# A change to a kernel

A Trainium2 kernel in raw Bass. Each change is traced through the code before it is run; then its result is given, and at the end why.

## The inputs

From the reference program:

~~~python
D_MODEL = 1024
BATCH = 1
SEQ = 128
DEPTH = 2
DEC_BATCH = 1
DEC_SEQ = 256
PAST_LEN = 128
GRID_W = 64
BLOCK_Q = 128
ROPE_BASE = 10000.0
EPS = 1e-6
N_BRANCH = 4
BRANCH_WIDTH = D_MODEL // 2
A_HEAD_DIM = 64
A_HEADS = BRANCH_WIDTH // A_HEAD_DIM
A_KV_HEADS = 2
B_GROUPS = 4
B_GROUP_DIM = BRANCH_WIDTH // B_GROUPS
B_CHUNK = 128
C_HEADS = 4
C_HEAD_DIM = BRANCH_WIDTH // C_HEADS
C_CHUNK = 128
D_HEADS = 4
D_VDIM = BRANCH_WIDTH // D_HEADS
D_HALF_DIM = D_VDIM // 2
PEER_HEADS = 8
PEER_NKEYS = 128
PEER_EXPERTS = PEER_NKEYS * PEER_NKEYS
PEER_QDIM = 256
PEER_TOPK = 16
PEER_BLOCK = 128
ALPHA = (2 * DEPTH) ** 0.25
BETA = (8 * DEPTH) ** -0.25
IN_WIDTH = sum(IN_SPLITS)
IN_SPLIT_POINTS = tuple(int(p) for p in np.cumsum(IN_SPLITS)[:-1])
kernel_name = 'hybrid_flow_backbone_step'
F32 = jnp.float32
~~~

The reference program's inputs, by name, type and shape:

~~~text
x_prompt: float32 [1, 128, 1024]
x_sample: float32 [1, 256, 1024]
cache_a_k: float32 [1, 2, 128, 2, 64]
cache_a_v: float32 [1, 2, 128, 2, 64]
cache_d_k: float32 [1, 2, 128, 4, 2, 64]
cache_d_v: float32 [1, 2, 128, 4, 128]
state_c_C: float32 [1, 2, 2, 4, 128, 128]
state_c_n: float32 [1, 2, 2, 4, 128]
state_c_m: float32 [1, 2, 2, 4]
c: float32 [1, 1024]
c_ctx: float32 [1024]
w_mod: float32 [2, 1024, 6144]
b_mod: float32 [2, 6144]
w_in: float32 [2, 1024, 9488]
attn_qk_gain: float32 [2, 2, 64]
gmlp_ws: float32 [2, 4, 128, 128]
gmlp_b: float32 [2, 4, 128]
mlstm_gate_bias: float32 [2, 2, 2, 4]
mlstm_gn: float32 [2, 4, 128]
diff_lambda: float32 [2, 4, 64]
diff_gn: float32 [2, 4, 128]
w_branch: float32 [2, 4, 512, 1024]
w_out: float32 [2, 1024, 1024]
ln_g: float32 [2, 2, 1024]
ln_b: float32 [2, 2, 1024]
peer_wq: float32 [2, 1024, 2048]
peer_keys: float32 [2, 8, 2, 128, 128]
peer_u: float32 [2, 16384, 1024]
peer_v: float32 [2, 16384, 1024]
~~~

## The kernel

This version passes the check below. Parts that the changes do not touch are left out, as marked.

~~~python
import math
from contextlib import ExitStack
import concourse.bass as bass
from concourse import mybir
DM = 1024
DEPTH = 2
P = 128
TILES = 3
T = TILES * P
KC = DM // P
BW = DM // 2
AH, AG, AD = 8, 2, 64
CH, CD = 4, 128
DH, DD, DV = 4, 64, 128
# ... lines 15 to 17 left out
PH, PKEYS, PTOP, PQ = 8, 128, 16, 128
EXPERTS = PKEYS * PKEYS
PICKS = PH * PTOP
# ... lines 21 to 44 left out
MERGE_ORDER = (0, 3, 1, 2)
MERGES = [(n, j) for n in MERGE_ORDER for j in range(KC)]
GAP = 2
C_FILL = [MERGES[GAP * g:GAP * (g + 1)] for g in range(2 * len(C_UNITS))]
LAST_MERGES = MERGES[GAP * 2 * len(C_UNITS):]
# ... lines 50 to 58 stand in the diff
    return out
def tensor_jobs():
    out = mod_jobs(0)
    for l in range(DEPTH):
        out += [("xT", l, t, hf) for t in range(TILES) for hf in range(2)]
# ... lines 64 to 66 left out
        for i in range(len(A_UNITS) + LAG_V):
# ... lines 68 to 71 left out
            if i >= LAG_V and (i - LAG_V) % AH == 0:
                out.append(("oA", l, (i - LAG_V) // AH))
# ... lines 74 to 107 left out
        out += [("out", l, hf, t) for hf in range(2) for t in range(TILES)]
        for t in range(TILES):
            out += [("x2T", l, t, 0), ("x2T", l, t, 1)]
        for t in range(TILES):
# ... lines 112 to 122 stand in the diff
    for j in jobs:
        if j[0] in HELD:
            b = HELD[j[0]][held % 2]
# ... lines 126 to 131 left out
    return out
N_PARAMS = 16
# ... lines 134 to 140 stand in the diff
            out += [(("wg", l, n, 0), ("gate", l, n, 3)), (("wb", l, n), ("br", l, n, 7)),
                    (("wg", l, n, 1), ("gate", l, n, 7))]
        out += [(("out", l, hf), ("out", l, hf, TILES - 1)) for hf in range(2)]
# ... lines 144 to 150 stand in the diff
          mlstm_gn, diff_lambda, diff_gn, w_branch, w_out, ln_g, ln_b, peer_wq, peer_keys, peer_u,
          peer_v, consts, y_prompt, y_sample, new_a_k, new_a_v, new_d_k, new_d_v, new_c_C, new_c_n,
          new_c_m):
    f32, u32 = mybir.dt.float32, mybir.dt.uint32
    ALU, ACT, X = mybir.AluOpType, mybir.ActivationFunctionType, mybir.AxisListType.X
    ctx = ExitStack()
    with ctx:
# ... lines 158 to 160 left out
        def sem(name):
            if name not in named:
                named[name] = ctx.enter_context(nc.semaphore(name))
            return named[name]
        x = sb("x", TILES * DM).rearrange("p (t d) -> p t d", t=TILES)
        hT = sb("hT", KC * T).rearrange("p (c t) -> p c t", c=KC)
        ring = sb("ring", RING * SLOT_W).rearrange("p (s n) -> p s n", s=RING)
        work = sb("work", 3076)
        cst = sb("cst", 1024 + 32)
        pars = sb("pars", 1180)
        states = sb("states", 2 * 2 * CH * (CD + 1))
# ... lines 172 to 197 left out
        merged = arena[:, d_at:d_at + KC * T].rearrange("p (c t) -> p c t", c=KC)
# ... lines 199 to 204 left out
        qTp = take(16 * T).rearrange("p (b t) -> p b t", b=16)
        keysT = take(16 * P).rearrange("p (b k) -> p b k", b=16)
        S = take(16 * PKEYS).rearrange("p (b k) -> p b k", b=16)
        cand = take(2048)
# ... lines 209 to 214 stand in the diff
        diag = work[:, 0:512].rearrange("p (h s) -> p h s", h=CH)
        kws = diag
        Mx = work[:, 512:1024].rearrange("p (h s) -> p h s", h=CH)
        Wc = work[:, 1024:1536].rearrange("p (h s) -> p h s", h=CH)
        WT = work[:, 1536:2048].rearrange("p (h s) -> p h s", h=CH)
        ND = work[:, 2048:2048 + CH * (CD + 1)].rearrange("p (h e) -> p h e", h=CH)
        tmp = work[:, 2564:2564 + 512]
        kd_flat = kTD.rearrange("p g k -> p (g k)")
        sg = kd_flat[:, 0:2 * T].rearrange("p (s k) -> p s k", s=2)
# ... lines 224 to 230 stand in the diff
        rope_cs = cst[:, 768:1024].rearrange("p (a t d) -> p a t d", a=2, t=2)
        iota16 = cst[:, 1024:1040]
# ... lines 233 to 242 left out
        c_state = states[:, 0:2 * SW].rearrange("p (a h e) -> p a h e", a=2, h=CH)
        c_new = states[:, 2 * SW:4 * SW].rearrange("p (a h e) -> p a h e", a=2, h=CH)
        modcol = small[:, 0:128].rearrange("p (l a c n) -> p l a c n", l=DEPTH, a=4, c=KC)
        silu_c = small[:, 128:144].rearrange("p (c n) -> p c n", c=KC)
# ... lines 247 to 264 left out
        idx_slot = sb("idx_slot", 2 * SLOTS, u32).rearrange("p (a s) -> p a s", a=2)
# ... lines 266 to 269 left out
        tops = states[:, 0:256].rearrange("p (b k) -> p b k", b=16)
        ixs_u = states[:, 256:512].bitcast(u32).rearrange("p (b k) -> p b k", b=16)
        ixs_f = states[:, 512:768].rearrange("p (b k) -> p b k", b=16)
        best = states[:, 768:896].rearrange("p (h k) -> p h k", h=PH)
        pos = states[:, 896:1024].bitcast(u32).rearrange("p (h k) -> p h k", h=PH)
        pos_p = states[:, 1024:1152].bitcast(u32).rearrange("p (h k) -> p h k", h=PH)
# ... lines 276 to 284 stand in the diff
        turn = turns(jobs)
        filled = [sem(f"bank{i}_filled") for i in range(8)]
        emptied = [sem(f"bank{i}_emptied") for i in range(8)]
        loads = weight_loads()
        load_at = {key: i for i, (key, _) in enumerate(loads)}
        slot_loaded = [sem(f"weights{i}_loaded") for i in range(RING)]
        def wait_filled(eng, *job):
            b, k = turn[job]
            eng.wait_ge(filled[b], k + 1)
            return bank[b]
        def wait_emptied(eng, *job):
            b, k = turn[job]
            eng.wait_ge(emptied[b], k + 1)
        def empties(eng, ins, *job):
            b, k = turn[job]
            ins.then_inc(emptied[b], 1)
            eng.wait_ge(emptied[b], k + 1)
        def slot(eng, *key):
            i = load_at[key]
            if eng is not None:
                eng.wait_ge(slot_loaded[i % RING], 16 * (i // RING + 1))
            return ring[:, i % RING, :]
        def n_of(l, t):
            return l * TILES + t
        block = ctx.enter_context(nc.Block())
        @block.sync
        def _(sp):
# ... lines 312 to 314 left out
            def load(key):
                i = load_at[key]
                if i >= RING:
                    wait_filled(sp, *loads[i - RING][1])
                dst = ring[:, i % RING, :]
                kind, l = key[0], key[1]
# ... lines 321 to 330 stand in the diff
                    _, s, w = BLOCKS[key[2]]
                    sp.dma_start(dst[:, 0:KC * w].rearrange("p (c n) -> p c n", c=KC),
                                 w_in[l, :, s:s + w].rearrange("(c p) n -> p c n", p=P))\
                      .then_inc(slot_loaded[i % RING], 16)
                    return
                elif kind == "wg":
                    s = C_GATES + key[2] * DM + key[3] * 512
                    src = w_in[l, :, s:s + 512]
                elif kind == "wb":
                    sp.dma_start(dst.rearrange("p (c n) -> p c n", c=4),
                                 w_branch[l, key[2]].rearrange("(c p) n -> p c n", p=P))\
                      .then_inc(slot_loaded[i % RING], 16)
                    return
                elif kind == "out":
                    src = w_out[l, :, key[2] * 512:(key[2] + 1) * 512]
                elif kind == "q":
                    src = peer_wq[l, :, key[2] * 512:(key[2] + 1) * 512]
                else:
                    sp.dma_start(dst[:, 0:16 * PQ].rearrange("p (b d) -> p b d", b=16),
                                 peer_keys[l].rearrange("h a k d -> k (h a) d")).then_inc(slot_loaded[i % RING], 16)
                    return
                sp.dma_start(dst.rearrange("p (c n) -> p c n", c=KC), src.rearrange("(c p) n -> p c n", p=P))\
                  .then_inc(slot_loaded[i % RING], 16)
# ... lines 354 to 360 stand in the diff
                    load(("proj", l, b))
                if l:
                    sp.wait_ge(sem("x_final"), n_of(l - 1, TILES - 1) + 1)
                pl = sem("params_loaded")
                sp.dma_start(gains, attn_qk_gain[l].rearrange("a d -> (a d)").partition_broadcast(P)).then_inc(pl, 16)
                sp.dma_start(cg_bias, mlstm_gate_bias[l].rearrange("a b h -> (a b h)").partition_broadcast(P)).then_inc(pl, 16)
                sp.dma_start(lam_v, diff_lambda[l].rearrange("a d -> (a d)").partition_broadcast(P)
                             .rearrange("p (a b d) -> p a b d", a=2, b=2)).then_inc(pl, 16)
                sp.dma_start(gn, mlstm_gn[l].rearrange("h d -> (h d)").partition_broadcast(P)).then_inc(pl, 16)
                sp.dma_start(dgn, diff_gn[l].rearrange("h d -> (h d)").partition_broadcast(P)).then_inc(pl, 16)
# ... lines 371 to 375 left out
                sp.dma_start(m_lat.rearrange("p a h -> p (a h)"),
                             state_c_m[0, l].rearrange("a h -> (a h)").partition_broadcast(P)).then_inc(pl, 16)
# ... lines 378 to 383 left out
                for b in range(RING, len(BLOCKS)):
                    load(("proj", l, b))
                for n in MERGE_ORDER:
                    load(("wg", l, n, 0))
# ... lines 388 to 394 stand in the diff
                sp.dma_start(gl1[:, 2, :], ln_g[l, 0].partition_broadcast(P)).then_inc(g1, 16)
                sp.dma_start(gl1[:, 3, :], ln_b[l, 0].partition_broadcast(P)).then_inc(g1, 16)
                for hf in range(2):
                    load(("out", l, hf))
# ... lines 399 to 415 stand in the diff
                sp.wait_ge(sem("x_final"), n_of(DEPTH - 1, t) + 1)
                sp.dma_start(y_sample[0, (t - 1) * P:t * P, :], x[:, t, :]).then_inc(sem("y_stored"), 16)
            sp.wait_ge(sem("y_stored"), 48)
        @block.tensor
        def _(pe):
            at = [0]
            def begin(*job):
                assert jobs[at[0]] == job, (jobs[at[0]], job)
                at[0] += 1
                b, k = turn[job]
                if k:
                    pe.wait_ge(emptied[b], k)
                return bank[b]
            def done(ins, *job):
                ins.then_inc(filled[turn[job][0]], 1)
            def transposes(job, srcs):
                out = begin(*job)
# ... lines 433 to 444 stand in the diff
                        wait_emptied(pe, "mod", l, j)
                        for i in range(4):
                            last = pe.matmul(out[:, 2 * i:2 * i + 2], m_stage[:, j % 2, i * P:(i + 1) * P],
                                             ident[0:2, 0:2], start=True, stop=True)
                        done(last, "mcol", l, j)
            pe.wait_ge(sem("consts_loaded"), 16)
            pe.wait_ge(sem("silu_ready"), 1)
            modulation(0)
            for l in range(DEPTH):
                if l == 0:
                    pe.wait_ge(sem("x_loaded"), 32)
                for t in range(TILES):
                    if l:
                        pe.wait_ge(sem("x_final"), n_of(l - 1, t) + 1)
                    for hf in range(2):
                        transposes(("xT", l, t, hf), [x[:, t, (4 * hf + i) * P:(4 * hf + i + 1) * P] for i in range(4)])
# ... lines 461 to 494 left out
                for t in range(TILES):
                    pe.wait_ge(sem("qa_ready"), n_of(l, t) + 1)
# ... lines 497 to 505 left out
                for i in range(n_a + LAG_V):
                    if i < n_a:
                        t, h = A_UNITS[i]
                        k0, nk = KEY_SLOTS[t][0] * P, len(KEY_SLOTS[t]) * P
                        half = slice(64 * (h % 2), 64 * (h % 2) + 64)
# ... lines 511 to 532 left out
                for t in range(TILES):
                    pe.wait_ge(sem("qd_ready"), n_of(l, t) + 1)
# ... lines 535 to 542 left out
                for i in range(n_d + LAG_V):
                    if i < n_d:
                        t, h = D_UNITS[i]
                        k0, nk = KEY_SLOTS[t][0] * P, len(KEY_SLOTS[t]) * P
                        for j in range(2):
                            half = slice(64 * j, 64 * j + 64)
# ... lines 549 to 572 left out
                for t in range(TILES):
                    pe.wait_ge(sem("vn_ready"), n_of(l, t) + 1)
# ... lines 575 to 657 left out
                for t in range(TILES):
                    pe.wait_ge(sem("x_mid"), n_of(l, t) + 1)
                    for hf in range(2):
                        transposes(("x2T", l, t, hf), [x[:, t, (4 * hf + i) * P:(4 * hf + i + 1) * P] for i in range(4)])
                for t in range(TILES):
                    for hf in range(2):
                        wait_emptied(pe, "x2T", l, t, hf)
                        transposes(("h2", l, t, hf), [hT[:, 4 * hf + i, t * P:(t + 1) * P] for i in range(4)])
                for j in range(2 * PH):
                    wq = slot(pe, "q", l, j // 4).rearrange("p (c n) -> p c n", c=KC)
                    out = begin("q", l, j)
                    for k in range(KC):
                        last = pe.matmul(out[:, 0:T], wq[:, k, (j % 4) * P:(j % 4 + 1) * P], hT[:, k, :],
                                         start=k == 0, stop=k == KC - 1)
# ... lines 672 to 677 left out
                for j in range(2 * PH):
                    wait_emptied(pe, "q", l, j)
                for t in range(TILES):
                    for i in range(4):
                        out = begin("sc", l, t, i)
                        for k in range(4):
# ... lines 684 to 691 stand in the diff
            steps = [0]
            def step(ins):
                ins.then_inc(sem("act_steps"), 1)
                steps[0] += 1
                act.wait_ge(sem("act_steps"), steps[0])
            def copy_out(job, dst, width=512, scale=None):
                src = wait_filled(act, *job)[:, 0:width]
                if len(dst.shape) == 3:
                    src = src.rearrange("p (a b) -> p a b", a=dst.shape[1])
                if scale is None:
# ... lines 702 to 709 stand in the diff
                    job = ("proj", l, b, t)
                    if name == "cg":
                        copy_out(job, cg[:, t, :], 16)
                    elif name == "ck":
                        copy_out(job, ck[:, t, :], 512, CD ** -0.5)
                    elif name == "cv":
                        copy_out(job, cv[:, t, :, 0:CD])
                    elif name == "co":
                        src = wait_filled(act, *job)
                        empties(act, act.activation(co[:, t, :], src, ACT.Sigmoid), *job)
                    else:
                        copy_out(job, {"aq": aq, "akv": akv, "dq": dq, "dk": dk, "dv": dv, "bu": bu,
                                       "bv": bv, "cq": cq}[name][:, t, :], w)
                def merge(n, j):
# ... lines 724 to 727 left out
                    empties(act, act.activation(sg[:, j % 2, :], src[:, 0:T], ACT.Sigmoid), "gate", l, n, j)
# ... lines 729 to 731 left out
                copy_out(("wsT", l), wsT)
                for t in range(TILES):
                    copy_out(("qTA", l, t), qTA[:, :, t * P:(t + 1) * P])
                for s in range(4):
                    copy_out(("kTA", l, s), kTA[:, :, s * P:(s + 1) * P], 256)
                n_a = len(A_UNITS)
                for i in range(n_a):
                    t, h = A_UNITS[i]
                    nk = len(KEY_SLOTS[t]) * P
                    if i >= 6:
                        wait_filled(act, "pTA", l, i - 6)
                    act.wait_ge(sem("a_negmax"), l * n_a + i + 1)
                    src = wait_filled(act, "sA", l, i)
                    step(act.activation(pr[:, i % 6, 0:nk], src[:, 0:nk], ACT.Exp, bias=negm[:, i:i + 1],
                                        scale=AD ** -0.5, accum_out=sums[:, i:i + 1]))
                    act.sem_inc(emptied[turn["sA", l, i][0]], 1)
# ... lines 748 to 752 left out
                for t in range(TILES):
                    copy_out(("qTD", l, t), qTD[:, :, t * P:(t + 1) * P])
# ... lines 755 to 760 left out
                for i in range(n_d + LAG_T):
                    if i < n_d:
# ... lines 763 to 768 left out
                        for j in range(2):
                            act.wait_ge(sem("d_negmax"), 2 * (l * n_d + i) + j + 1)
                            src = wait_filled(act, "sD", l, i, j)
                            step(act.activation(pr[:, (2 * i + j) % 6, 0:nk], src[:, 0:nk], ACT.Exp,
                                                bias=negm[:, 2 * i + j:2 * i + j + 1], scale=DD ** -0.5,
                                                accum_out=sums[:, 2 * i + j:2 * i + j + 1]))
                            act.sem_inc(emptied[turn["sD", l, i, j][0]], 1)
# ... lines 776 to 802 left out
                for u, (t, a) in enumerate(C_UNITS):
# ... lines 804 to 818 left out
                    for p2 in range(2):
                        src = wait_filled(act, "num", l, u, p2).rearrange("p (h e) -> p h e", h=2)[:, :, 0:CD + 1]
                        empties(act, act.copy(ND[:, 2 * p2:2 * p2 + 2, :], src), "num", l, u, p2)
                    for n, j in C_FILL[2 * u + 1]:
                        merge(n, j)
                for t in range(TILES):
                    copy_out(("yT", l, 2, t), yT[2][:, :, t * P:(t + 1) * P])
# ... lines 826 to 828 left out
                for t in range(TILES):
                    for hf in range(2):
                        copy_out(("h2", l, t, hf), h2[:, t, hf * 512:(hf + 1) * 512])
                for j in range(2 * PH):
                    copy_out(("q", l, j), qTp[:, j, :], T)
                for i in range(4):
# ... lines 835 to 847 stand in the diff
        @block.vector
        def _(v):
            steps = [0]
            def step(ins):
                ins.then_inc(sem("vec_steps"), 1)
                steps[0] += 1
                v.wait_ge(sem("vec_steps"), steps[0])
# ... lines 855 to 859 left out
            def bc(ap, shape, axis):
                return ap.unsqueeze(axis).to_broadcast(shape)
            def rope(src, n, t):
# ... lines 863 to 870 left out
                step(v.tensor_tensor(s3, s3, bc(rope_cs[:, 0, t, :], [P, n, 64], 1), ALU.mult))
                step(v.tensor_tensor(src, src, tmp[:, 0:n * 64], ALU.add))
            def rms_heads(src, n, d):
                s3 = src.rearrange("p (n d) -> p n d", n=n)
                step(v.tensor_tensor(tmp[:, 0:n * d], src, src, ALU.mult))
                step(v.tensor_reduce(ms[:, 0:n], tmp[:, 0:n * d].rearrange("p (n d) -> p n d", n=n), X, ALU.add))
                step(v.tensor_scalar(ms[:, 0:n], ms[:, 0:n], 1.0 / d, EPS, ALU.mult, ALU.add))
                inv_sqrt(n)
                step(v.tensor_tensor(s3, s3, bc(rs[:, 0:n], [P, n, d], 2), ALU.mult))
            def modulate(job, l, t, hf, which):
                src = wait_filled(v, *job)
                cond = 0 if t == 0 else 1
                for i in range(4):
                    k = 4 * hf + i
                    last = v.tensor_scalar(hT[:, k, t * P:(t + 1) * P], src[:, i * P:(i + 1) * P],
# ... lines 886 to 909 stand in the diff
                step(last)
                step(v.bn_aggr(aggr[:, 0, :], stats[:, 0:2, :].rearrange("p a s -> p (a s)")))
                step(v.tensor_scalar(ms[:, 0:1], aggr[:, 0, 1:2], EPS, None, ALU.add))
                inv_sqrt(1)
                step(v.tensor_scalar(xt, xt, aggr[:, 0, 0:1], rs[:, 0:1], ALU.subtract, ALU.mult))
                step(v.tensor_tensor(xt, xt, lg, ALU.mult))
                step(v.tensor_tensor(xt, xt, lb, ALU.add))
            v.memset(small[:, 468:472], 0.0)
# ... lines 918 to 924 stand in the diff
                    for hf in range(2):
                        modulate(("xT", l, t, hf), l, t, hf, 0)
# ... lines 927 to 930 left out
                step(v.tensor_reduce(lam_e, tmp[:, 0:128].rearrange("p (a d) -> p a d", a=2), X, ALU.add))
                v.sem_inc(sem("lam_sums"), 1)
                for t in range(TILES):
# ... lines 934 to 936 left out
                    step(v.tensor_tensor(q3, q3, bc(gains[:, 0, :], [P, AH, AD], 1), ALU.mult))
# ... lines 938 to 1018 left out
                        empties(v, v.tensor_copy(yD[:, t, :], bank[turn["oD", l, t][0]]), "oD", l, t)
# ... lines 1020 to 1066 left out
                def merge(n, j):
                    wait_emptied(v, "gate", l, n, j)
                    src = wait_filled(v, "br", l, n, j)[:, 0:T]
                    dst = merged[:, j, :] if n == MERGE_ORDER[0] else prod
# ... lines 1071 to 1080 left out
                for u, (t, a) in enumerate(C_UNITS):
# ... lines 1082 to 1097 left out
                    if u in C_UPDATES:
                        dst = m_lat[:, a, :] if t else m_out[:, a, :]
# ... lines 1100 to 1173 left out
                for hf in range(2):
                    cols = slice(hf * 512, (hf + 1) * 512)
                    for t in range(TILES):
                        src = wait_filled(v, "out", l, hf, t)
                        empties(v, v.tensor_tensor(z, src, gl1[:, 0 if t == 0 else 1, cols], ALU.mult),
                                "out", l, hf, t)
                        step(v.scalar_tensor_tensor(out=x[:, t, cols], in0=x[:, t, cols], scalar=ALPHA, in1=z,
                                                    op0=ALU.mult, op1=ALU.add))
                        v.sem_inc(sem("x_mixed"), 1)
                for t in range(TILES):
                    layer_norm(x[:, t, :], gl1[:, 2, :], gl1[:, 3, :])
                    v.sem_inc(sem("x_mid"), 1)
                for t in range(TILES):
# ... lines 1187 to 1193 stand in the diff
                    r3 = rep.rearrange("p (b k) -> p b k", b=16)
                    for b in range(16):
                        last = v.max(tops[:, b, 0:8], S[:, b, :])
                    step(last)
                    for b in range(16):
                        v.max_index(ixs_u[:, b, 0:8], tops[:, b, 0:8], S[:, b, :])
                        last = v.match_replace(r3[:, b, :], tops[:, b, 0:8], S[:, b, :], -3.0e38)
                    step(last)
                    v.sem_inc(sem("scores_used"), 1)
# ... lines 1203 to 1225 left out
                    for h in range(PH):
                        last = v.max_index(pos[:, h, 8:16], best[:, h, 8:16], q3[:, h, :])
                    step(last)
                    r4 = rep.rearrange("p (h a b) -> p h a b", h=PH, a=PTOP)
                    x4 = ixs_f.rearrange("p (h a) k -> p h a k", a=2)
                    for a, dst in ((0, e_a), (1, e_b)):
# ... lines 1232 to 1236 left out
                        step(v.tensor_tensor(r4, bc(pos_f, [P, PH, PTOP, PTOP], 3),
                                             iota16.unsqueeze(1).unsqueeze(1).to_broadcast([P, PH, PTOP, PTOP]),
                                             ALU.is_equal))
# ... lines 1240 to 1246 stand in the diff
                    v.sem_inc(sem("gate_args"), 1)
                    v.wait_ge(sem("gate_exps"), n + 1)
# ... lines 1249 to 1254 stand in the diff
                    with v.Fori(0, ROUNDS // 2) as k:
                        for half in range(2):
                            c8 = k * 2 + half
                            for j in range(SLOTS):
                                v.wait_ge(sem(f"row{j}_loaded"), (c8 + (2 * n * ROUNDS + 1)) * 16)
                                v.tensor_tensor_reduce(out=rows[:, j, :], in0=rows[:, j, :], in1=h2[:, t, :],
                                                       scale=1.0, scalar=0.0, op0=ALU.mult, op1=ALU.add,
                                                       accum_out=dots[:, half, j:j + 1])\
                                 .then_inc(sem("rows_free"), 1)
                            v.wait_ge(sem("rows_free"), c8 * SLOTS + (used0 + 2 * SLOTS))
                            v.tensor_copy(act_a[:, bass.ds(c8 * SLOTS, SLOTS)], dots[:, half, :])\
# ... lines 1266 to 1275 stand in the diff
                             .then_inc(sem("coefs_ready"), 1)
                            v.wait_ge(sem("coefs_ready"), c8 + (n * ROUNDS + 1))
                            for j in range(SLOTS):
                                v.wait_ge(sem(f"row{j}_loaded"), (c8 + (2 * n * ROUNDS + ROUNDS + 1)) * 16)
                                v.scalar_tensor_tensor(out=acc, in0=rows[:, j, :], scalar=coefs[:, half, j:j + 1],
                                                       in1=acc, op0=ALU.mult, op1=ALU.add)\
                                 .then_inc(sem("rows_free"), 1)
                                v.wait_ge(sem("rows_free"), c8 * SLOTS + (used0 + PICKS + SLOTS + j + 1))
                    v.wait_ge(sem("gl2_loaded"), 16 * (4 * l + (3 if t == 0 else 4)))
                    step(v.tensor_tensor(acc, acc, gl2[:, 0, :], ALU.mult))
                    step(v.scalar_tensor_tensor(out=x[:, t, :], in0=x[:, t, :], scalar=ALPHA, in1=acc,
# ... lines 1287 to 1294 stand in the diff
            def powers(count):
                for _ in range(count):
# ... lines 1297 to 1314 stand in the diff
                wait_emptied(g, "proj", l, BLK["akv"], 0)
                kv = sem("kv_stored")
# ... lines 1317 to 1322 left out
                powers(2 * TILES)
# ... lines 1324 to 1328 left out
                with nc.allow_non_contiguous_dma("one column of the states"):
                    for a in range(2):
                        g.dma_start(new_c_n[0, l, a].rearrange("h d -> d h"), c_new[:, a, :, CD]).then_inc(st, 16)
                g.dma_start(new_c_m[0, l].rearrange("a h -> (a h)").unsqueeze(0),
                            m_out[0:1].rearrange("p a h -> p (a h)")).then_inc(st, 16)
                powers(TILES)
                powers(TILES)
                for t in range(TILES):
                    n = n_of(l, t)
                    g.wait_ge(sem("idx_ready"), n + 1)
# ... lines 1339 to 1362 stand in the diff
        "state_c_m", "c", "c_ctx", "w_mod", "b_mod", "w_in", "attn_qk_gain", "gmlp_ws", "gmlp_b",
        "mlstm_gate_bias", "mlstm_gn", "diff_lambda", "diff_gn", "w_branch", "w_out", "ln_g", "ln_b",
        "peer_wq", "peer_keys", "peer_u", "peer_v"]
_OUTS = [(1, P, DM), (1, 2 * P, DM), (1, DEPTH, P, AG, AD), (1, DEPTH, P, AG, AD), (1, DEPTH, P, DH, 2, DD),
         (1, DEPTH, P, DH, DV), (1, DEPTH, 2, CH, CD, CD), (1, DEPTH, 2, CH, CD), (1, DEPTH, 2, CH)]
# ... lines 1368 to 1406 left out
~~~

## The check

Each version is built for the chip and then run in the instruction-level simulator with its race detector on. The run must end, and the outputs must be finite and agree with the reference within bounds. A version can fail by a data race, a semaphore race, a deadlock, NaN or inf, wrong values, a read of memory that it has not written, or a refusal by the build. The simulator fills memory that was never written with NaN and refuses most reads of bytes that still belong to an earlier tile.

## Change 1, to the kernel above

~~~diff
--- before.py
+++ after.py
@@ -50,9 +50,13 @@
 assert [n for n, _ in LAST_MERGES] == [2] * KC
 SLOTS = 8
 ROUNDS = PICKS // SLOTS
-def mod_jobs(l):
+MODS = 12
+EARLY_MODS = 4
+PE_ROUNDS = 4
+PE_PICKS = PE_ROUNDS * SLOTS
+def mod_jobs(l, first=0, last=MODS):
     out = []
-    for j in range(12):
+    for j in range(first, last):
         out.append(("mod", l, j))
         if j // 2 in (0, 1, 3, 4):
             out.append(("mcol", l, j))
@@ -112,11 +116,16 @@
             out += [("h2", l, t, 0), ("h2", l, t, 1)]
         out += [("q", l, j) for j in range(2 * PH)]
         out += [("kT", l, i) for i in range(4)]
-        out += [("sc", l, t, i) for t in range(TILES) for i in range(4)]
+        out += [("sc", l, 0, i) for i in range(4)]
         if l + 1 < DEPTH:
-            out += mod_jobs(l + 1)
+            out += mod_jobs(l + 1, 0, EARLY_MODS)
+        out += [("sc", l, 1, i) for i in range(4)]
+        if l + 1 < DEPTH:
+            out += mod_jobs(l + 1, EARLY_MODS)
+        out += [("sc", l, 2, i) for i in range(4)]
+        out += [("vsum", l, t, hf) for t in range(TILES - 1) for hf in range(2)]
     return out
-HELD = {"oA": (6, 7), "oD": (6, 7)}
+HELD = {"oA": (6, 7), "oD": (6, 7), "vsum": (6, 7)}
 BANKS = 6
 def turns(jobs):
     used, out, i, held = [0] * 8, {}, 0, 0
@@ -134,7 +143,7 @@
 RING = 3
 SLOT_W = KC * 512
 def weight_loads():
-    out = [(("mod", 0, j), ("mod", 0, j)) for j in range(12)]
+    out = [(("mod", 0, j), ("mod", 0, j)) for j in range(MODS)]
     for l in range(DEPTH):
         out += [(("proj", l, b), ("proj", l, b, TILES - 1)) for b in range(len(BLOCKS))]
         for n in MERGE_ORDER:
@@ -144,7 +153,7 @@
         out += [(("q", l, c), ("q", l, 4 * c + 3)) for c in range(4)]
         out += [(("keys", l), ("kT", l, 3))]
         if l + 1 < DEPTH:
-            out += [(("mod", l + 1, j), ("mod", l + 1, j)) for j in range(12)]
+            out += [(("mod", l + 1, j), ("mod", l + 1, j)) for j in range(MODS)]
     return out
 def build(nc, x_prompt, x_sample, cache_a_k, cache_a_v, cache_d_k, cache_d_v, state_c_C, state_c_n,
           state_c_m, c, c_ctx, w_mod, b_mod, w_in, attn_qk_gain, gmlp_ws, gmlp_b, mlstm_gate_bias,
@@ -209,6 +218,7 @@
         rep = take(2048)
         rows = take(SLOTS * DM).rearrange("p (s d) -> p s d", s=SLOTS)
         acc = take(DM)
+        spread_w = qTp.rearrange("p b t -> p (b t)")[:, 0:PE_PICKS * P].rearrange("p (k q) -> p k q", k=PE_PICKS)
         gl2 = hT.rearrange("p c t -> p (c t)").rearrange("p (a d) -> p a d", a=3)
         pr = work[:, 0:6 * 384].rearrange("p (s k) -> p s k", s=6)
         pt = work[:, 6 * 384:8 * 384].rearrange("p (s k) -> p s k", s=2)
@@ -224,7 +234,7 @@
         prod = kd_flat[:, 2 * T:3 * T]
         z = work[:, 0:512]
         m_stage = work[0:2, 0:1024].rearrange("p (s n) -> p s n", s=2)
-        b_stage = work[0:2, 1024:2048].rearrange("p (s n) -> p s n", s=2)
+        b_stage = work[0:1, 1024:2048].rearrange("p (s n) -> p s n", s=2)
         ident, ones = cst[:, 0:128], cst[:, 128:256]
         tri = cst[:, 256:512].rearrange("p (a t) -> p a t", a=2)
         negmask = cst[:, 512:768].rearrange("p (a t) -> p a t", a=2)
@@ -276,9 +286,9 @@
         pos_f = states[:, 1152:1280].rearrange("p (h k) -> p h k", h=PH)
         e_a = states[:, 1280:1408].rearrange("p (h k) -> p h k", h=PH)
         e_b = states[:, 1408:1536].rearrange("p (h k) -> p h k", h=PH)
-        idx = states[:, 1536:1664].bitcast(u32)
-        act_a = states[:, 1664:1792]
-        coef = states[:, 1792:1920]
+        idx = states[:, 1536:1792].bitcast(u32).rearrange("p (a k) -> p a k", a=2)
+        act_a = states[:, 1792:1920]
+        coef = states[:, 1920:2048]
         bank = [ctx.enter_context(nc.psum_tensor(f"bank{i}", [P, 512], f32))[:, :] for i in range(8)]
         mod_dram = nc.dram_tensor("mod_rows", (DEPTH, 2, 6 * DM), f32, kind="Internal").ap()
         jobs = tensor_jobs()
@@ -321,10 +331,10 @@
                 if kind == "mod":
                     j = key[2]
                     if j >= 2 or l:
-                        wait_emptied(sp, "mod", *((l, j - 2) if j >= 2 else (l - 1, 10 + j)))
+                        wait_filled(sp, "mod", *((l, j - 2) if j >= 2 else (l - 1, MODS - 2 + j)))
                     if l and j == 0:
                         sp.wait_ge(sem("x_mixed"), 2 * TILES * l)
-                    sp.dma_start(b_stage[:, j % 2, :], b_mod[l, j * 512:(j + 1) * 512].partition_broadcast(2))\
+                    sp.dma_start(b_stage[:, j % 2, :], b_mod[l, j * 512:(j + 1) * 512].unsqueeze(0))\
                       .then_inc(sem(f"b_mod{j % 2}_loaded"), 16)
                     src = w_mod[l, :, j * 512:(j + 1) * 512]
                 elif kind == "proj":
@@ -354,7 +364,7 @@
             with nc.allow_non_contiguous_dma("columns of small vectors"):
                 sp.dma_start(cond_raw[:, :, 0], c_ctx.rearrange("(c p) -> p c", p=P)).then_inc(sem("cond_loaded"), 16)
                 sp.dma_start(cond_raw[:, :, 1], c[0].rearrange("(c p) -> p c", p=P)).then_inc(sem("cond_loaded"), 16)
-            for j in range(12):
+            for j in range(MODS):
                 load(("mod", 0, j))
             for l in range(DEPTH):
                 for b in range(RING):
@@ -388,7 +398,8 @@
                     load(("wb", l, n))
                     load(("wg", l, n, 1))
                 wait_filled(sp, "yT", l, 2, TILES - 1)
-                sp.wait_ge(sem("mod_stored"), 16 * 12 * (l + 1))
+                for i in range(2):
+                    sp.wait_ge(sem(f"mod_stored{i}"), 16 * MODS // 2 * (l + 1))
                 g1 = sem("gl1_loaded")
                 for n in range(2):
                     sp.dma_start(gl1[:, n, :], mod_dram[l, n, 2 * DM:3 * DM].partition_broadcast(P)).then_inc(g1, 16)
@@ -399,17 +410,20 @@
                 for k in range(4):
                     load(("q", l, k))
                 load(("keys", l))
+                if l + 1 < DEPTH:
+                    for j in range(RING):
+                        load(("mod", l + 1, j))
                 wait_filled(sp, "q", l, 2 * PH - 1)
                 wait_filled(sp, "h2", l, TILES - 1, 1)
                 g2 = sem("gl2_loaded")
                 sp.dma_start(gl2[:, 0, :], mod_dram[l, 0, 5 * DM:6 * DM].partition_broadcast(P)).then_inc(g2, 16)
                 sp.dma_start(gl2[:, 1, :], ln_g[l, 1].partition_broadcast(P)).then_inc(g2, 16)
                 sp.dma_start(gl2[:, 2, :], ln_b[l, 1].partition_broadcast(P)).then_inc(g2, 16)
+                if l + 1 < DEPTH:
+                    for j in range(RING, MODS):
+                        load(("mod", l + 1, j))
                 sp.wait_ge(sem("x_final"), n_of(l, 0) + 1)
                 sp.dma_start(gl2[:, 0, :], mod_dram[l, 1, 5 * DM:6 * DM].partition_broadcast(P)).then_inc(g2, 16)
-                if l + 1 < DEPTH:
-                    for j in range(12):
-                        load(("mod", l + 1, j))
             sp.wait_ge(sem("x_final"), n_of(DEPTH - 1, 0) + 1)
             sp.dma_start(y_prompt[0], x[:, 0, :]).then_inc(sem("y_stored"), 16)
             for t in (1, 2):
@@ -433,12 +447,14 @@
                 for i, s in enumerate(srcs):
                     last = pe.transpose(out[:, i * P:(i + 1) * P], s, ident)
                 done(last, *job)
-            def modulation(l):
-                for j in range(12):
+            def modulation(l, first=0, last_j=MODS):
+                for j in range(first, last_j):
                     out = begin("mod", l, j)
+                    pe.wait_ge(sem(f"b_mod{j % 2}_loaded"), 16 * (MODS // 2 * l + j // 2 + 1))
+                    pe.matmul(out[0:2, :], ones[0:1, 0:2], b_stage[:, j % 2, :], start=True, stop=False)
                     w = slot(pe, "mod", l, j).rearrange("p (c n) -> p c n", c=KC)
                     for k in range(KC):
-                        last = pe.matmul(out[0:2, :], silu_c[:, k, :], w[:, k, :], start=k == 0, stop=k == KC - 1)
+                        last = pe.matmul(out[0:2, :], silu_c[:, k, :], w[:, k, :], start=False, stop=k == KC - 1)
                     done(last, "mod", l, j)
                     if j // 2 in (0, 1, 3, 4):
                         out = begin("mcol", l, j)
@@ -684,8 +700,23 @@
                             last = pe.matmul(out[:, k * P:(k + 1) * P], qTp[:, 4 * i + k, t * P:(t + 1) * P],
                                              keysT[:, 4 * i + k, :], start=True, stop=True)
                         done(last, "sc", l, t, i)
-                if l + 1 < DEPTH:
-                    modulation(l + 1)
+                    if l + 1 < DEPTH and t < 2:
+                        modulation(l + 1, *((0, EARLY_MODS) if t == 0 else (EARLY_MODS, MODS)))
+                for t in range(TILES - 1):
+                    n = n_of(l, t)
+                    out = [begin("vsum", l, t, hf) for hf in range(2)]
+                    pe.wait_ge(sem("weights_spread"), l * (TILES - 1) + t + 1)
+                    for c8 in range(PE_ROUNDS):
+                        for j in range(SLOTS):
+                            i = c8 * SLOTS + j
+                            pe.wait_ge(sem(f"row{j}_loaded"), (2 * n * ROUNDS + ROUNDS + c8 + 1) * 16)
+                            for hf in range(2):
+                                last = pe.matmul(out[hf], spread_w[:, i, :], rows[:, j, hf * 512:(hf + 1) * 512],
+                                                 start=i == 0, stop=i == PE_PICKS - 1)
+                            last.then_inc(sem("rows_free"), 1)
+                    pe.wait_ge(sem("rows_free"), (2 * n + 1) * PICKS + SLOTS + PE_PICKS)
+                    for hf in range(2):
+                        pe.sem_inc(filled[turn["vsum", l, t, hf][0]], 1)
             assert at[0] == len(jobs)
         @block.scalar
         def _(act):
@@ -702,8 +733,31 @@
                     empties(act, act.copy(dst, src), *job)
                 else:
                     empties(act, act.mul(dst, src, scale), *job)
+            def modulation(l, first=0, last_j=MODS):
+                if l and first == 0:
+                    act.wait_ge(sem("x_mixed"), 2 * TILES * l)
+                for j in range(first, last_j):
+                    src = wait_filled(act, "mod", l, j)
+                    if j >= 2 or l:
+                        act.wait_ge(sem(f"mod_stored{j % 2}"), 16 * (MODS // 2 * l + j // 2))
+                        jj, ll = (j - 2, l) if j >= 2 else (MODS - 2 + j, l - 1)
+                        if jj // 2 in (0, 1, 3, 4):
+                            wait_filled(act, "mcol", ll, jj)
+                    empties(act, act.copy(m_stage[:, j % 2, :], src[0:2, :]), "mod", l, j)
+                    act.dma_start(mod_dram[l, :, j * 512:(j + 1) * 512], m_stage[:, j % 2, :])\
+                       .then_inc(sem(f"mod_stored{j % 2}"), 16)
+                    if j // 2 in (0, 1, 3, 4):
+                        src = wait_filled(act, "mcol", l, j)
+                        a = {0: 0, 1: 1, 3: 2, 4: 3}[j // 2]
+                        dst = modcol[:, l, a, 4 * (j % 2):4 * (j % 2) + 4, :].rearrange("p c n -> p (c n)")
+                        if a % 2:
+                            last = act.activation(dst, src[:, 0:8], ACT.Identity, bias=1.0)
+                        else:
+                            last = act.copy(dst, src[:, 0:8])
+                        empties(act, last, "mcol", l, j)
             act.wait_ge(sem("cond_loaded"), 32)
             act.activation(silu_c, cond_raw, ACT.Sigmoid).then_inc(sem("cond_sigmoid"), 1)
+            modulation(0)
             for l in range(DEPTH):
                 def project(b, t):
                     name, _, w = BLOCKS[b]
@@ -835,13 +889,20 @@
                     copy_out(("kT", l, i), keysT[:, 4 * i:4 * i + 4, :])
                 for t in range(TILES):
                     n = n_of(l, t)
-                    if t:
-                        act.wait_ge(sem("scores_used"), n)
-                    for i in range(4):
-                        copy_out(("sc", l, t, i), S[:, 4 * i:4 * i + 4, :])
+                    if t == 0:
+                        for i in range(4):
+                            copy_out(("sc", l, t, i), S[:, 4 * i:4 * i + 4, :])
+                        if l + 1 < DEPTH:
+                            modulation(l + 1, 0, EARLY_MODS)
+                    if t + 1 < TILES:
+                        act.wait_ge(sem("scores_used"), n + 1)
+                        for i in range(4):
+                            copy_out(("sc", l, t + 1, i), S[:, 4 * i:4 * i + 4, :])
                     act.wait_ge(sem("gate_args"), n + 1)
                     step(act.activation(best, best, ACT.Exp))
                     act.sem_inc(sem("gate_exps"), 1)
+                    if l + 1 < DEPTH and t == 0:
+                        modulation(l + 1, EARLY_MODS)
                     act.wait_ge(sem("dots_ready"), n + 1)
                     step(act.activation(act_a, act_a, ACT.Gelu))
                     act.sem_inc(sem("gelu_ready"), 1)
@@ -886,24 +947,6 @@
                                            modcol[:, l, which + 1, k, cond:cond + 1],
                                            modcol[:, l, which, k, cond:cond + 1], ALU.mult, ALU.add)
                 empties(v, last, *job)
-            def modulation(l):
-                for j in range(12):
-                    src = wait_filled(v, "mod", l, j)
-                    v.wait_ge(sem(f"b_mod{j % 2}_loaded"), 16 * (6 * l + j // 2 + 1))
-                    if j >= 2 or l:
-                        v.wait_ge(sem(f"mod_stored{j % 2}"), 16 * (6 * l + j // 2))
-                        jj, ll = (j - 2, l) if j >= 2 else (10 + j, l - 1)
-                        if jj // 2 in (0, 1, 3, 4):
-                            wait_filled(v, "mcol", ll, jj)
-                    empties(v, v.tensor_tensor(m_stage[:, j % 2, :], src[0:2, :], b_stage[:, j % 2, :], ALU.add),
-                            "mod", l, j)
-                    v.sem_inc(sem("mod_row"), 1)
-                    if j // 2 in (0, 1, 3, 4):
-                        src = wait_filled(v, "mcol", l, j)
-                        a = {0: 0, 1: 1, 3: 2, 4: 3}[j // 2]
-                        dst = modcol[:, l, a, 4 * (j % 2):4 * (j % 2) + 4, :].rearrange("p c n -> p (c n)")
-                        add = 1.0 if a % 2 else 0.0
-                        empties(v, v.tensor_scalar(dst, src[:, 0:8], add, None, ALU.add), "mcol", l, j)
             def layer_norm(xt, lg, lb):
                 for i in range(2):
                     last = v.bn_stats(stats[:, i, :], xt[:, i * 512:(i + 1) * 512])
@@ -918,7 +961,7 @@
             v.wait_ge(sem("cond_sigmoid"), 1)
             v.tensor_tensor(silu_c, silu_c, cond_raw, ALU.mult).then_inc(sem("silu_ready"), 1)
             v.wait_ge(sem("consts_loaded"), 16)
-            modulation(0)
+            v.wait_ge(sem("ms_set"), 1)
             for l in range(DEPTH):
                 lam_init = 0.8 - 0.6 * math.exp(-0.3 * l)
                 for t in range(TILES):
@@ -1187,7 +1230,7 @@
                     for hf in range(2):
                         modulate(("x2T", l, t, hf), l, t, hf, 2)
                 v.wait_ge(sem("state_stored"), 16 * 5 * (l + 1))
-                for t in range(TILES):
+                def pick_experts(t):
                     n = n_of(l, t)
                     for i in range(4):
                         wait_emptied(v, "sc", l, t, i)
@@ -1240,7 +1283,7 @@
                         step(v.tensor_tensor(r4, r4, bc(x4[:, :, a, :], [P, PH, PTOP, PTOP], 2), ALU.mult))
                         step(v.tensor_reduce(dst, r4, X, ALU.add))
                     step(v.tensor_scalar(e_a, e_a, float(PKEYS), float(l * EXPERTS), ALU.mult, ALU.add))
-                    step(v.tensor_tensor(idx.rearrange("p (h k) -> p h k", h=PH), e_a, e_b, ALU.add))
+                    step(v.tensor_tensor(idx[:, n % 2, :].rearrange("p (h k) -> p h k", h=PH), e_a, e_b, ALU.add))
                     v.sem_inc(sem("idx_ready"), 1)
                     step(v.tensor_copy(gmax, best[:, :, 0]))
                     step(v.tensor_tensor(best, best, bc(gmax, [P, PH, PTOP], 2), ALU.subtract))
@@ -1249,6 +1292,9 @@
                     step(v.tensor_reduce(gmax, best, X, ALU.add))
                     step(v.reciprocal(gmax, gmax))
                     step(v.tensor_tensor(best, best, bc(gmax, [P, PH, PTOP], 2), ALU.mult))
+                pick_experts(0)
+                for t in range(TILES):
+                    n = n_of(l, t)
                     used0 = 2 * PICKS * n
                     if n == 0:
                         v.sem_inc(sem("rows_free"), SLOTS)
@@ -1266,10 +1312,20 @@
                              .then_inc(sem("dots_kept"), 1)
                             v.wait_ge(sem("dots_kept"), c8 + (n * ROUNDS + 1))
                     v.sem_inc(sem("dots_ready"), 1)
-                    step(v.memset(acc, 0.0))
                     v.wait_ge(sem("gelu_ready"), n + 1)
                     step(v.tensor_tensor(coef, act_a, best.rearrange("p h k -> p (h k)"), ALU.mult))
-                    with v.Fori(0, ROUNDS // 2) as k:
+                    if t + 1 < TILES:
+                        wait_filled(v, "sc", l, TILES - 1, 3)
+                        step(v.tensor_tensor(spread_w, bc(ident, [P, PE_PICKS, P], 1),
+                                             bc(coef[:, 0:PE_PICKS], [P, PE_PICKS, P], 2), ALU.mult))
+                        v.sem_inc(sem("weights_spread"), 1)
+                        pick_experts(t + 1)
+                        for hf in range(2):
+                            src = wait_filled(v, "vsum", l, t, hf)
+                            empties(v, v.tensor_copy(acc[:, hf * 512:(hf + 1) * 512], src), "vsum", l, t, hf)
+                    else:
+                        step(v.memset(acc, 0.0))
+                    with v.Fori(PE_ROUNDS // 2 if t + 1 < TILES else 0, ROUNDS // 2) as k:
                         for half in range(2):
                             c8 = k * 2 + half
                             v.tensor_copy(coefs[:, half, :], coef[:, bass.ds(c8 * SLOTS, SLOTS)])\
@@ -1287,8 +1343,6 @@
                                                 op0=ALU.mult, op1=ALU.add))
                     layer_norm(x[:, t, :], gl2[:, 1, :], gl2[:, 2, :])
                     v.sem_inc(sem("x_final"), 1)
-                    if l + 1 < DEPTH and t == 1:
-                        modulation(l + 1)
         @block.gpsimd
         def _(g):
             done = [0]
@@ -1297,18 +1351,9 @@
                     done[0] += 1
                     g.wait_ge(sem("squares_ready"), done[0])
                     g.tensor_tensor(rs, ms, nhalf, ALU.pow).then_inc(sem("roots_ready"), 1)
-            def store_rows(l):
-                for j in range(12):
-                    g.wait_ge(sem("mod_row"), 12 * l + j + 1)
-                    g.dma_start(mod_dram[l, :, j * 512:(j + 1) * 512], m_stage[:, j % 2, :])\
-                     .then_inc(sem(f"mod_stored{j % 2}"), 16)
-                g.wait_ge(sem("mod_stored0"), 16 * 6 * (l + 1))
-                g.wait_ge(sem("mod_stored1"), 16 * 6 * (l + 1))
-                g.sem_inc(sem("mod_stored"), 16 * 12)
             g.memset(ms, 1.0).then_inc(sem("ms_set"), 1)
             g.wait_ge(sem("ms_set"), 1)
             g.wait_ge(sem("consts_loaded"), 16)
-            store_rows(0)
             for l in range(DEPTH):
                 powers(2 * TILES)
                 g.wait_ge(sem("ak_ready"), l + 1)
@@ -1339,24 +1384,27 @@
                     for phase, table in enumerate((peer_u, peer_v)):
                         flat = table.rearrange("l e d -> (l e) d")
                         base = (2 * n + phase) * ROUNDS
-                        with g.Fori(0, ROUNDS // 2) as k:
-                            for half in range(2):
-                                c8 = k * 2 + half
-                                g.wait_ge(sem("rows_free"), c8 * SLOTS + (base * SLOTS + 1))
+                        def gather(r, half):
+                            g.wait_ge(sem("rows_free"), r * SLOTS + (base * SLOTS + 1))
+                            g.sem_inc(sem("slots_claimed"), 1)
+                            g.tensor_copy(idx_slot[:, half, :], idx[:, n % 2, bass.ds(r * SLOTS, SLOTS)])\
+                             .then_inc(sem("indices_ready"), 1)
+                            g.wait_ge(sem("indices_ready"), r + (base + 1))
+                            g.sem_inc(sem("slots_claimed"), 1)
+                            for j in range(SLOTS):
+                                g.wait_ge(sem("rows_free"), r * SLOTS + (base * SLOTS + j + 1))
                                 g.sem_inc(sem("slots_claimed"), 1)
-                                g.tensor_copy(idx_slot[:, half, :], idx[:, bass.ds(c8 * SLOTS, SLOTS)])\
-                                 .then_inc(sem("indices_ready"), 1)
-                                g.wait_ge(sem("indices_ready"), c8 + (base + 1))
-                                g.sem_inc(sem("slots_claimed"), 1)
-                                for j in range(SLOTS):
-                                    g.wait_ge(sem("rows_free"), c8 * SLOTS + (base * SLOTS + j + 1))
-                                    g.sem_inc(sem("slots_claimed"), 1)
-                                    g.indirect_dma_start(rows[:, j, :], None, flat,
-                                                         bass.IndirectOffsetOnAxis(ap=idx_slot[:, half, j:j + 1], axis=0))\
-                                     .then_inc(sem(f"row{j}_loaded"), 16)
-                    powers(1)
-                    if l + 1 < DEPTH and t == 1:
-                        store_rows(l + 1)
+                                g.indirect_dma_start(rows[:, j, :], None, flat,
+                                                     bass.IndirectOffsetOnAxis(ap=idx_slot[:, half, j:j + 1], axis=0))\
+                                 .then_inc(sem(f"row{j}_loaded"), 16)
+                        gather(0, 0)
+                        if t and phase == 0:
+                            powers(1)
+                        with g.Fori(0, ROUNDS // 2 - 1) as k:
+                            gather(k * 2 + 1, 1)
+                            gather(k * 2 + 2, 0)
+                        gather(ROUNDS - 1, 1)
+                powers(1)
             g.wait_ge(sem("kv_stored"), 64 * DEPTH)
             g.wait_ge(sem("state_stored"), 16 * 5 * DEPTH)
 _INS = ["x_prompt", "x_sample", "cache_a_k", "cache_a_v", "cache_d_k", "cache_d_v", "state_c_C", "state_c_n",
~~~

### Trace

1. The diff, hunk by hunk.
- Constants MODS=12, EARLY_MODS=4, PE_ROUNDS=4, PE_PICKS=32; `mod_jobs` takes a range.
- Job list: sc tile 0, mods 0-3, sc tile 1, mods 4-11, sc tile 2, four `vsum` jobs in held banks 6 and 7.
- Weight lists use MODS.
- `spread_w` views `qTp`; `b_stage` shrinks to one partition; `idx` gets two buffers; `act_a` and `coef` move.
- SP: bias reload waits on a filled bank, `mod_stored0/1` replace `mod_stored`, and the next layer's mod loads come earlier.
- PE: the bias is a K=1 matmul; sc and mods interleave; a new `vsum` loop increments `rows_free`.
- ACT takes over modulation and its stores.
- DVE: modulation leaves, `pick_experts` runs a tile ahead, `spread_w` is built, the value loop starts at `PE_ROUNDS // 2` for t=0,1.
- Pool: `store_rows` leaves; the gather loop is peeled, with `powers(1)` moved.

2. Space and shapes. `states` has 2*2*4*129 = 2064 columns and `coef` ends at 2048. `spread_w` takes 32*128 = 4096 columns of qTp's 16*384 = 6144. Each vsum output is 512 fp32, one bank. Both fit.

3. Bias matmul. `ones[0:1, 0:2]` against `b_stage[:, j % 2, :]` has K=1 and gives 2x512, with `start=True`; the eight others have `start=False`, so they accumulate over bits set by the first, as the Trainium skill's PSUM page describes. PE waits for `16 * (6*l + j//2 + 1)`: j=0 gives 16, j=11 gives 96, layer 1 j=0 gives 112. The reload of a b_stage half waits for mod j-2 filled, whose increment is on the last matmul, after the bias read. Closed.

4. Does `m_stage` get overwritten while its store reads it? ACT waits `mod_stored{j % 2}` >= 16*(6l + j//2): 16 at j=2, 80 at j=10, 96 at layer 1 j=0. It also waits for the `mcol` filled that read that half. `empties` waits for the copy before the DMA is issued. SP waits 96*(l+1) on both store semaphores. Ordered.

5. Can the earlier mod loads block? With RING=3, mod (1,0) replaces q chunk 2, mod 1 replaces q chunk 3, mod 2 replaces keys. Mod 2's bias also needs mod 0 filled, which comes after sc tile 0 on PE; that needs no gl2. ACT copies sc tile 0 and then runs mods 0-3. Mods 4-11 follow sc tile 1, and ACT reaches them after `gate_exps`, before `dots_ready`. No cycle appears.

6. Is spreading into `qTp` ordered against score matmuls? `wait_filled(v, "sc", l, TILES - 1, 3)` is on the last score job; the skill states that matmuls complete in program order. That closes the overwrite. Between t=0 and t=1, `vsum` filled is signalled after PE waits for all its matmuls, and DVE reads vsum before going on, so the second spread is safe.

7. `rows_free` at n=0. DVE gives 8, then 128 for the dots: 136. PE increments 32 times, once per row after its second half, giving 168. PE waits `(0+1)*128 + 8 + 32` = 168. The DVE value loop then begins at c8=4, and its first row wait is 32 + 0 + 128 + 8 + 0 + 1 = 169, met by its own increment. For the last round c8=15, j=7: 120+128+8+8 = 264 = 168+96. The row count agrees.

8. Row loads. PE c8=0 waits `row{j}_loaded` at 17*16 and c8=3 at 20*16. DVE c8=4 waits (4+17)*16 = 21*16, which is the next gather. The peeled Pool loop runs rounds 0, then 1,2 up to 13,14, then 15: sixteen. Indices agree, and halves alternate 0,1,0.

9. The other counter in the shortened loop. Each trip does `tensor_copy(coefs[:, half, :], ...)` with `.then_inc(sem("coefs_ready"), 1)`, then `v.wait_ge(sem("coefs_ready"), c8 + (n * ROUNDS + 1))`. Before the change, n=0 ran c8=0..15 and the waits were 1..16, one increment before each. Now for t=0 the loop is `v.Fori(2, 8)`, so c8 starts at 4. What is the value at the first wait? The increments so far at n=0 are one, from the copy just before. The wait asks for 4 + 0 + 1 = 5.

10. Does anything supply the missing four? The printed vsum path increments `weights_spread`, `rows_free`, filled and emptied, none of them `coefs_ready`. The new t<2 branch holds the spread, `pick_experts(t + 1)` and two copies into `acc`, with no `sem_inc` of that name. The left-out lines inside `pick_experts` are score ranking and index arithmetic carried over unchanged; the old code's count balanced without an increment there. Could k count from 0 instead? The same c8 selects `coef` columns and the 169 in step 7, both of which need k=2 first. So the wait needs 5 with 1 present, and the only printed increments stand behind it on the same DVE queue.

11. Does `dots_kept` suffer alike? Its loop still runs `Fori(0, ROUNDS // 2)`: 16 increments a tile, waits c8 + 16n + 1. It balances.

12. Would another fault come before? `pick_experts(1)` precedes the value loop. It waits for sc tile 1 emptied, done by ACT after `scores_used` reached 1. `idx[:, 1, :]` is a different half from the one Pool reads for n=0. `best` is rewritten after coef took it, by in-order steps. ACT's t=1 part copies sc tile 2 after `scores_used` is 2 and serves `gate_exps`, so DVE gets through. PE's vsum banks 6 and 7 were last emptied by oD. No race is met on this path.

13. Consequence. DVE stops in tile 0 of layer 0; `rows_free` stays at 168, Pool stalls once its eight rows are claimed, `x_final` never rises, so SP waits as well, and PE waits for the next `weights_spread`. This is certain on every schedule. The forecast is a hang at `coefs_ready`, ahead of any output comparison.

Verdict before the run: it deadlocks (chance of passing: 3 in 100).

### Result

The version failed with a data race.

~~~text
RaceCondition: Single-core race (core 0)
WRITE(work) without proper synchronization with prior op READ(work) that updates mod_stored0 to 96, but this WRITE only waited on mod_stored0 >= 80. The prior op is SDMA packets on HWDGE queue of Activation (qActDynamicHW) engines 0,1 (#10 on engine 0).
Prior Instruction I-5360 : ACT DMACopy wait:S[bank0_emptied]>=4 out=[dt.float32@mod_rows_set+5120:[[6144, 2], [1, 512]]] in=[dt.float32@work_set:[[3076, 2], [1, 512]]] queue=qActDynamicHW mode=Copy oob_is_err=True cce_op=AluOpType.bypass single_packet=False ant_dge_precooked=True  update:S[mod_stored0]+=16
Current Instruction I-5429 : ACT Activation wait:S[bank4_filled]>=8 out=[dt.float32@work_set:[[3076, 128], [1, 128]], dt.float32@small_set+184:[[512, 128], [1, 1]]] in=[dt.float32@bank4_set:[[512, 128], [1, 128]], dt.float32@small_set+160:[[512, 128], [1, 1]], 0.125, 0] func=ActivationFunctionType.Exp  update:S[act_steps]++1
~~~

## Trying a fix

The message sets ACT's Exp write into `work`, the store `pr[:, i % 6, 0:nk]`, against the DMA that reads `m_stage` for mod 10: offset 5120 is 10*512, and that DMA brings `mod_stored0` to 96. ACT had waited only for 80, at j=10. `empties` covers the copy, not the store. Mod 11 leaves `mod_stored1` equally open, as do both stores of layer 1. Step 4 checked reuse by later modulation rows, but not `pr`, which shares columns 0 to 1023. Deleting `store_rows` removed Pool's final waits. ACT must wait for 96*(l+1) on both semaphores; the end of `modulation` serves both layers and precedes every later use. Steps 9 and 10 name a second fault, still hidden: `coefs_ready` lacks `PE_ROUNDS` increments in each shortened tile, so these are supplied too.

~~~diff
--- before.py
+++ after.py
@@ -756,4 +756,7 @@
                             last = act.copy(dst, src[:, 0:8])
                         empties(act, last, "mcol", l, j)
+                if last_j == MODS:
+                    for i in range(2):
+                        act.wait_ge(sem(f"mod_stored{i}"), 16 * MODS // 2 * (l + 1))
             act.wait_ge(sem("cond_loaded"), 32)
             act.activation(silu_c, cond_raw, ACT.Sigmoid).then_inc(sem("cond_sigmoid"), 1)
@@ -1320,4 +1323,5 @@
                                              bc(coef[:, 0:PE_PICKS], [P, PE_PICKS, P], 2), ALU.mult))
                         v.sem_inc(sem("weights_spread"), 1)
+                        v.sem_inc(sem("coefs_ready"), PE_ROUNDS)
                         pick_experts(t + 1)
                         for hf in range(2):
~~~

Six stores per half give 96 per layer, so the new waits end and order both `m_stage` reads before `pr` is written. DVE's four extra increments plus its first copy make 5, the value awaited at c8=4; c8=15 reaches 16, and the next tile starts level. The PE value sums and the reordered gathers have not yet been run and may hide another race. The printed waits for them agree, which favours a pass. Chance of passing: 77 in 100.

The patched version deadlocked.

~~~text
DeadlockException: Deadlock detected!
simulate(): machine quiescent with 7 timeline(s) still parked — deadlock:
  Core 0: PE waits for DVE, DVE waits for PE.
  The program has branches, so an instruction said to be still to come may never run.
  Core 0: PE is stuck at I-2896 (EventSemaphore, just before kernel.py:714): bank6_emptied (Sem114) is 3 and must be >= 4. DVE I-9210 (TensorCopy, kernel.py:1329) would add 1, but DVE is stuck at it; 6 more instructions would add to it.
  Core 0: DVE is stuck at I-9210 (TensorCopy, kernel.py:1329): bank6_filled (Sem106) is 1 and must be >= 4. PE I-2994 (EventSemaphore, just before kernel.py:448) would add 1, but comes 66 instructions after I-2896, where PE is stuck; 2 more instructions would add to it.
[cut]
~~~

### A second try, on top of the first

The `mod_stored0` race is gone. Another fault shows that the race had hidden, and the first patch did not touch it. DVE waits for `bank6_filled` >= 4, which is `wait_filled` with k=3: `oA` tiles 0 and 2 and `oD` tile 1 took bank 6 before `vsum` 0. The semaphore is 1. PE is already at `vsum` tile 1, whose `begin` needs `bank6_emptied` 4, so that 1 is tile 0's `sem_inc`. The three held turns therefore never raised `filled`; their left-out code likely signals otherwise, as the printed `oD` copy reads `bank` without `wait_filled`. `emptied` does count them: it is 3. Bank 7 has the same three turns. A signal of its own must count only vsum tiles, so `vsum_ready` replaces `filled` on both sides for both banks. The message is cut.

~~~diff
--- before.py
+++ after.py
@@ -716,6 +716,5 @@
                             last.then_inc(sem("rows_free"), 1)
                     pe.wait_ge(sem("rows_free"), (2 * n + 1) * PICKS + SLOTS + PE_PICKS)
-                    for hf in range(2):
-                        pe.sem_inc(filled[turn["vsum", l, t, hf][0]], 1)
+                    pe.sem_inc(sem("vsum_ready"), 1)
             assert at[0] == len(jobs)
         @block.scalar
@@ -1325,6 +1324,7 @@
                         v.sem_inc(sem("coefs_ready"), PE_ROUNDS)
                         pick_experts(t + 1)
+                        v.wait_ge(sem("vsum_ready"), l * (TILES - 1) + t + 1)
                         for hf in range(2):
-                            src = wait_filled(v, "vsum", l, t, hf)
+                            src = bank[turn["vsum", l, t, hf][0]]
                             empties(v, v.tensor_copy(acc[:, hf * 512:(hf + 1) * 512], src), "vsum", l, t, hf)
                     else:
~~~

PE raises `vsum_ready` once per tile, after its wait for all rows, and DVE awaits 1, 2, 3 and 4 over both layers. Each next increment follows DVE's `weights_spread`, so none can race with an earlier wait. The copies still raise `emptied`, which PE's `begin` counts correctly. The shortened value loop and all of layer 1 but its modulation have yet to run, and a further ordering fault there is the remaining risk. Chance of passing: 82 in 100.

The patched version passed the check.

The run confirms that the three edits together pass; none was tested alone, and the patched version was not run on a chip. The patch cures the faults. It makes ACT wait for the last stores before projections and, for layer 1, before Gelu. "The printed waits for them agree" was false: `filled` lacked three increments. "The same three turns" is also false: bank 7's are `oA` 1 and `oD` 0 and 2. How the earlier held jobs signal stands in left-out lines; the second try inferred from the count of 1 that they do not raise `filled`.

## Why change 1 failed

The deciding rule, from the Trainium skill's DMA page, is that only the full completion semaphore shows that a DMA is done; issue from the same queue does not. Before the change, Pool's `store_rows(0)` waited for 96 on both semaphores before `powers(2 * TILES)`. The roots gate DVE's normalisation, then likely `qa_ready`, PE's scores and ACT's Exp. The middle of that chain is not printed.

A chip has no ordering either: a late read could store exponentials as modulation rows (not run).

The hang has another rule: a wait for `k + 1` works only if the semaphore has been raised once for every earlier turn of that bank, and then once for this turn. The change added `vsum` to `HELD`, whose turns are counted together, and waited on `filled`, which the earlier held jobs had not raised. A semaphore that only the vsum tiles raise needs no such history.

The trace in hindsight. Step 4 went wrong. It asked only whether a later `m_stage` copy overwrites the buffer, then closed with "SP waits 96*(l+1) on both store semaphores. Ordered." That wait guards SP's DRAM reads, not ACT's reuse of `work`.

Step 1 noted that `store_rows` leaves, but no step listed its two waits for 96. Step 12's "No race is met on this path" examined only the expert phase, and step 13 ranked the hang first although attention runs earlier.

Step 6 took "`vsum` filled is signalled" as enough and never compared the bank's turn number with its count. The first try showed DVE stuck there, before the value loop, so step 13's place for the hang, `coefs_ready`, was not the first one either.

The arithmetic of steps 9 and 10 holds from the printed lines: 5 required, 1 present. No run reached that hang. In the patched version the missing `PE_ROUNDS` increments come with `weights_spread`, and the waits balance.

To carry over. When DMA stores move to another engine's queue and the old issuer's final completion waits are deleted, find every alias of the staging buffer and check that its next writer is ordered after a wait for the last store's full count, on its own engine or through another, and not only after the count used for double buffering. When a new job joins a shared turn count, check that the semaphore that the new job waits on counts every earlier turn, or give the new job a count of its own.
